# A change to a kernel

A Trainium2 kernel in Tile. Each change is traced through the code before it is run; then its result is given, and at the end why.

## The inputs

From the reference program:

~~~python
D_MODEL = 1024
BATCH = 1
SEQ = 1024
DEPTH = 1
CHUNK = 64
GMLP_BLOCK = 128
GMLP_GROUPS = 4
GMLP_WIDTH = D_MODEL
GMLP_GROUP_DIM = GMLP_WIDTH // GMLP_GROUPS
SB_HEADS = 16
SB_HEAD_DIM = 64
SB_WIDTH = SB_HEADS * SB_HEAD_DIM
SB_QBLOCK = 128
D_FF = 2816
N_BRANCHES = 2
D_IN = 2 * GMLP_WIDTH + 3 * SB_WIDTH + N_BRANCHES * D_MODEL
EPS = 1e-6
kernel_name = "hybrid_gmlp_stickbreaking_macaron_block"
_drawn_inputs = setup_inputs
def setup_inputs(seed: int = 0) -> dict:
    key = jax.random.key(seed)
    ks = jax.random.split(key, 24)
    f32 = jnp.float32
    def nrm(k, shape, fan_in):
        return jax.random.normal(k, shape, f32) * (fan_in ** -0.5)
    def gain(k, shape):
        return 1.0 + 0.05 * jax.random.normal(k, shape, f32)
    L = DEPTH
    return {
        "x": jax.random.normal(ks[0], (BATCH, SEQ, D_MODEL), f32),
        "ff1_norm": gain(ks[1], (L, D_MODEL)),
        "ff1_w_gate": nrm(ks[2], (L, D_MODEL, D_FF), D_MODEL),
        "ff1_w_up": nrm(ks[3], (L, D_MODEL, D_FF), D_MODEL),
        "ff1_w_down": nrm(ks[4], (L, D_FF, D_MODEL), D_FF),
        "mix_norm": gain(ks[5], (L, D_MODEL)),
        "w_in": nrm(ks[6], (L, D_MODEL, D_IN), D_MODEL),
        "b_gate": 0.05 * jax.random.normal(ks[7], (L, N_BRANCHES * D_MODEL), f32),
        "gmlp_ln_g": gain(ks[8], (L, GMLP_GROUPS, GMLP_GROUP_DIM)),
        "gmlp_ln_b": 0.05 * jax.random.normal(ks[9], (L, GMLP_GROUPS, GMLP_GROUP_DIM), f32),
        "gmlp_w_s": nrm(ks[10], (L, GMLP_GROUPS, GMLP_BLOCK, GMLP_BLOCK), GMLP_BLOCK),
        "gmlp_b_s": 1.0 + 0.1 * jax.random.normal(ks[11], (L, GMLP_GROUPS, GMLP_BLOCK), f32),
        "w_branch_a": nrm(ks[12], (L, GMLP_WIDTH, D_MODEL), GMLP_WIDTH),
        "w_branch_b": nrm(ks[13], (L, SB_WIDTH, D_MODEL), SB_WIDTH),
        "w_out": nrm(ks[14], (L, D_MODEL, D_MODEL), D_MODEL),
        "ff2_norm": gain(ks[15], (L, D_MODEL)),
        "ff2_w_gate": nrm(ks[16], (L, D_MODEL, D_FF), D_MODEL),
        "ff2_w_up": nrm(ks[17], (L, D_MODEL, D_FF), D_MODEL),
        "ff2_w_down": nrm(ks[18], (L, D_FF, D_MODEL), D_FF),
        "final_norm": gain(ks[19], (D_MODEL,)),
    }
def setup_inputs(seed=0):
    import zlib
    import numpy as np
    out = dict(_drawn_inputs(seed))
    spreads = {}
    factors = {'b_gate': 5.74, 'gmlp_ln_g': 4.546, 'gmlp_ln_b': 4.081, 'ff2_norm': 3.284}
    for name, (base, spread) in spreads.items():
        noise = np.random.default_rng([zlib.crc32(name.encode()), seed]).standard_normal(out[name].shape)
        drawn = base * np.exp(spread * noise) if base else spread * noise
        out[name] = __import__('jax').numpy.asarray(drawn.astype(out[name].dtype))
    for name, factor in factors.items():
        out[name] = (out[name] * factor).astype(out[name].dtype)
    return out
~~~

## The kernel

This version passes the check below.

~~~python
from contextlib import ExitStack
import concourse.bass as bass
import concourse.tile as tile
from concourse import mybir
from concourse.masks import make_identity
F32 = mybir.dt.float32
F32R = mybir.dt.float32r
AF = mybir.ActivationFunctionType
ALU = mybir.AluOpType
PSUM = bass.MemoryType.PSUM
P = 128
S = 1024
D = 1024
DFF = 2816
NK = D // P
NT = S // P
HALF = 512
NHEAD = 16
HD = 64
EPS = 1e-6
XNF, XNB = 7, 5
GAT = 4
KPB, BTB, WTB, DVB = 3, 6, 3, 4
FCH = 2
C_U, C_V, C_Q, C_K, C_VV, C_GA, C_GB = 0, 1024, 2048, 3072, 4096, 5120, 6144
class Kernel:
    def __init__(self, ctx, tc, a, out):
        self.tc, self.nc, self.a, self.out, self.ctx = tc, tc.nc, a, out, ctx
        pool = lambda name, bufs, **k: ctx.enter_context(tc.tile_pool(name=name, bufs=bufs, **k))
        self.dram = pool("dram", 1, space=bass.MemoryType.DRAM)
        self.const = pool("const", 1)
        self.hp = pool("hp", 4)
        self.wp = pool("wp", 1, reuse_waits="tile")
    def mixer_psum(self, tag, name):
        bufs = {"p0": 3, "p1": 2, "p2": 2, "p3": 1}[tag]
        return self.ps.tile([P, HALF], F32, tag=tag, bufs=bufs, name=name)
    def load_w(self, src, a, b, early=False):
        nc = self.nc
        raw = self.wp.tile([P, 1024], F32, tag="raw", bufs=2, name="raw")
        nc.sync.dma_start(out=raw.rearrange("p (a b) -> p a b", a=a), in_=src)
        hi, lo = (self.wp.tile([P, 1024], F32R, tag="wf", bufs=6, name="wf") for _ in range(2))
        nc.scalar.copy(hi, raw)
        (nc.gpsimd if early else nc.vector).tensor_tensor(lo, raw, hi.bitcast(F32), op=ALU.subtract)
        return hi.rearrange("p (a b) -> p a b", a=a), lo.rearrange("p (a b) -> p a b", a=a)
    def load_cols(self, w, c0, kt0=0, nk=NK, n=P, early=False):
        src = w[kt0 * P:(kt0 + nk) * P, c0:c0 + n].rearrange("(k p) c -> p k c", p=P)
        return self.load_w(src, nk, n, early)
    def mm3(self, ps, lh, ll, rh, rl, first, last):
        mm = self.nc.tensor.matmul
        mm(ps, lhsT=lh, rhs=rh, start=first, stop=False)
        mm(ps, lhsT=lh, rhs=rl, start=False, stop=False)
        mm(ps, lhsT=ll, rhs=rh, start=False, stop=last)
    def split(self, hi, lo, src):
        self.nc.scalar.copy(hi, src)
        self.nc.vector.tensor_tensor(lo, src, hi.bitcast(F32), op=ALU.subtract)
    def proj_t(self, tag, wh, wl, half, rhs=None):
        ps = self.psum(tag, "pj")
        for k in range(NK):
            rh, rl = rhs(k, half) if rhs else (self.h[half][part][:, k, :] for part in range(2))
            self.mm3(ps, wh[:, k, :], wl[:, k, :], rh, rl, k == 0, k == NK - 1)
        return ps
    def proj_halves(self, *ws):
        ps = [self.psum("p0", "pj") for _ in ws]
        for q in range(2):
            qs = slice(q * 256, q * 256 + 256)
            for o, (wh, wl) in zip(ps, ws):
                for k in range(NK):
                    self.mm3(o[:, qs], wh[:, k, :], wl[:, k, :], *(self.h[0][part][:, k, qs] for part in range(2)), k == 0, k == NK - 1)
        return ps
    def utile(self, name, dt=F32, shape=(P, HALF)):
        return self.up.tile(list(shape), dt, tag="u", name=name)
    def gtile(self, name, dt=F32):
        return self.gp.tile([P, HALF], dt, tag="v", bufs=8, name=name)
    def rstd(self, x2, sq):
        nc = self.nc
        ss = self.np_.tile([P, 2], F32, tag="ss", bufs=2, name="ss")
        for i in (1, 0):
            nc.scalar.activation(sq, x2[i], AF.Square, accum_out=ss[:, i:i + 1])
        r = self.np_.tile([P, 2], F32, tag="rs", bufs=2, name="rs")
        nc.vector.tensor_scalar(r[:, 0:1], ss[:, 0:1], ss[:, 1:2], 1.0 / D, op0=ALU.add, op1=ALU.mult)
        nc.vector.tensor_scalar(r[:, 0:1], r[:, 0:1], EPS, None, op0=ALU.add)
        nc.gpsimd.tensor_tensor(r[:, 1:2], r[:, 0:1], self.neghalf, op=ALU.pow)
        return r[:, 1:2]
    def stats(self, x, gain, tiles, shared=True):
        nc = self.nc
        if shared:
            nc.gpsimd.tensor_tensor(tiles[1], x[1], gain[1], op=ALU.mult)
        r = self.rstd(x, tiles[0])
        def scale():
            nc.vector.scalar_tensor_tensor(tiles[0], x[0], r, gain[0], op0=ALU.mult, op1=ALU.mult)
            if shared:
                nc.scalar.activation(tiles[1], tiles[1], AF.Copy, scale=r)
            else:
                nc.vector.scalar_tensor_tensor(tiles[1], x[1], r, gain[1], op0=ALU.mult, op1=ALU.mult)
        return scale
    def normed(self, x, gain, tiles, shared=True):
        self.stats(x, gain, tiles, shared)()
    def gain(self, g):
        t = [self.utile("gain") for _ in range(2)]
        for i in range(2):
            self.nc.sync.dma_start(out=t[i], in_=g[i * HALF:(i + 1) * HALF].partition_broadcast(P))
        return t
    def new_h(self):
        return [[self.hp.tile([P, NK, HALF], F32R, tag="h", name=f"h{half}{part}") for part in range(2)] for half in range(2)]
    def norm_t(self, x, t, gain, h):
        half, c = t // 4, (t % 4) * P
        xns = [self.np_.tile([P, HALF], F32, tag="xn", bufs=XNF, name="xn") for _ in range(2)]
        scale = self.stats(x, gain, xns)
        def finish():
            for i, ps in enumerate(self.transposed(xns)):
                o = [h[half][part][:, i * 4:i * 4 + 4, c:c + P] for part in range(2)]
                self.split(o[0], o[1], ps.rearrange("p (k c) -> p k c", k=4))
        return scale, finish
    def form(self, pool, tag, bufs, src, sub=None):
        f = pool.tile([P, 2, HALF], F32R, tag=tag, bufs=bufs, name=tag)
        self.nc.scalar.copy(f[:, 0, :], src)
        (sub or self.nc.vector.tensor_tensor)(f[:, 1, :], src, f[:, 0, :].bitcast(F32), op=ALU.subtract)
        return f
    def sums(self, tile, a11, a12, a21, a22):
        tt = self.nc.vector.tensor_tensor
        s1, s2, s3, s4 = (tile() for _ in range(4))
        tt(s1, a21, a22, op=ALU.add)
        tt(s2, s1, a11, op=ALU.subtract)
        tt(s3, a11, a21, op=ALU.subtract)
        tt(s4, a12, s2, op=ALU.subtract)
        return s1, s2, s3, s4
    def mm3f(self, ps, lh, ll, rh, rl, first, last):
        mm = self.nc.tensor.matmul
        mm(ps, lhsT=lh, rhs=rh, start=first, stop=False, skip_group_check=True)
        mm(ps, lhsT=lh, rhs=rl, start=False, stop=False, skip_group_check=True)
        mm(ps, lhsT=ll, rhs=rh, start=False, stop=last, skip_group_check=True)
    def transposed(self, xn):
        ps = []
        for x in xn:
            p = self.psum("p2", "nt")
            for k in range(4):
                self.nc.tensor.matmul(p[:, k * P:(k + 1) * P], lhsT=x[:, k * P:(k + 1) * P], rhs=self.ident, is_transpose=True, start=k == 0, stop=True, skip_group_check=True)
            ps.append(p)
        return ps
    def put(self, form, t, src, sub):
        c = (t % 4) * P
        hi, lo = form[:, :, 0, c:c + P], form[:, :, 1, c:c + P]
        r3 = src.rearrange("p (k c) -> p k c", k=4)
        self.nc.scalar.copy(hi, r3)
        sub(lo, r3, hi.bitcast(F32), op=ALU.subtract)
    def first_forms(self):
        return {n: self.hp.tile([P, 4, 2, HALF], F32R, tag="h", name=n) for n in ("B11", "B21")}
    def lo_forms(self, t, xn, T):
        for name, n in zip(("B11", "B21"), self.transposed(xn)):
            self.put(T[name], t, n, self.nc.vector.tensor_tensor)
    def plus(self, ps, sign, form, t):
        c = (t % 4) * P
        for part in range(2):
            self.nc.tensor.matmul(ps, lhsT=self.unit[sign], rhs=form[:, :, part, c:c + P], start=False, stop=True, skip_group_check=True)
    def hi_forms(self, t, xn, T, tmp):
        tt = self.nc.vector.tensor_tensor
        diff = tmp("diff", 2)
        self.nc.gpsimd.tensor_tensor(diff, xn[1], xn[0], op=ALU.subtract)
        b12, b22 = self.transposed(xn)
        d = self.transposed([diff])[0]
        self.put(T["T3"], t, d, tt)
        self.put(T["B22"], t, b22, tt)
        self.plus(b12, -1, T["B11"], t)
        self.put(T["T1"], t, b12, tt)
        def second():
            self.plus(d, 1, T["B11"], t)
            self.put(T["T2"], t, d, tt)
        def third():
            self.plus(d, -1, T["B21"], t)
            self.put(T["T4"], t, d, tt)
        return second, third
    def ffn(self, xsrc, gain_src, wg, wu, wd, before, after, T=None):
        nc, tc, tt = self.nc, self.tc, self.nc.vector.tensor_tensor
        nff, nj, nhead = DFF // P, DFF // P // 2, 4
        ready = T is not None
        scratch = {n: self.dram.tile([nj * P, D], F32, name=f"{self.stage}_{n}") for n in ("a11a12", "s2s1", "s3s4", "a22t4", "t2t1", "t3")}
        def dst(n, j, i=None):
            cs = slice(0, D) if i is None else slice(i * HALF, (i + 1) * HALF)
            return scratch[n][j * P:(j + 1) * P, cs]
        cut = lambda y: [y[:, i * HALF:(i + 1) * HALF] for i in range(2)]
        with ExitStack() as outer:
            fps = outer.enter_context(tc.tile_pool(name="fps", bufs=8, space=PSUM, reuse_waits="tile"))
            self.psum = lambda tag, name: fps.tile([P, HALF], F32, tag="ps", name=name)
            bp, count = None, {"raw": 0, "wf": 0}
            def rawt():
                count["raw"] += 1
                own = bp and count["raw"] % 2 == 0
                return (bp if own else self.wp).tile([P, D], F32, tag="raw", bufs=2, name="raw")
            def wform(src, sub=None):
                count["wf"] += 1
                own = bp and count["wf"] % 4 == 0
                return self.form(bp if own else self.wp, "wf", 2 if own else 6, src, sub)
            right = lambda name, bufs: tc.tile_pool(name=name, bufs=bufs, side="right", reuse_waits="tile")
            with right("tp", 3) as tp, right("pg", 1) as pg:
                T = T or self.first_forms()
                for i, n in enumerate(("T2", "T1", "T3", "T4", "B22")):
                    T[n] = (self.hp if i < 2 else tp).tile([P, 4, 2, HALF], F32R, tag="h", name=n)
                def weights(w, f):
                    r = rawt()
                    nc.sync.dma_start(out=r.rearrange("p (k c) -> p k c", k=NK), in_=w[:, f * P:(f + 1) * P].rearrange("(k p) c -> p k c", p=P))
                    return cut(r)
                def passes(ps, f, right, first, last=True, cs=slice(0, HALF)):
                    for k in range(4):
                        ks = slice(k * P, (k + 1) * P)
                        self.mm3f(ps[:, cs], f[:, 0, ks], f[:, 1, ks], T[right][:, k, 0, cs], T[right][:, k, 1, cs], first and k == 0, last and k == 3)
                def product(ps, src, right, first, last=True):
                    passes(ps, wform(src), right, first, last)
                def head(f, sub=None):
                    gate = weights(wg, f)
                    return [gate, [wform(g, sub) for g in gate], None, None]
                def head_part(h, cs=slice(0, HALF), which=(2, 3)):
                    first = cs.start == 0
                    for n, right in ((2, "B11"), (3, "B21")):
                        if n in which:
                            h[n] = h[n] or self.psum("ps", "pba"[n - 2:n])
                            passes(h[n], h[1][n - 2], right, first, True, cs)
                def head_end(h):
                    gate, _, b, a = h
                    glo = pg.tile([P, HALF], F32, tag="glo", bufs=4, name="glo")
                    nc.scalar.copy(glo, b)
                    tt(glo, a, glo, op=ALU.add)
                    return gate, b, glo
                left = lambda name: tc.tile_pool(name=name, bufs=1, reuse_waits="tile")
                with left("xp") as xp, left("pre") as pre, tc.manual_schedule(engines={mybir.EngineType.PE, mybir.EngineType.SP}):
                    tmp = lambda tag, bufs: pre.tile([P, HALF], F32, tag=tag, bufs=bufs, name=tag)
                    self.np_ = pre
                    gain = xp.tile([P, D], F32, tag="gain", name="gain")
                    x, xn, heads, rest = {}, {}, {}, {}
                    def load(t):
                        x[t] = xp.tile([P, D], F32, tag="xr", bufs=3, name="xr")
                        nc.sync.dma_start(out=x[t], in_=xsrc[t * P:(t + 1) * P, :])
                    def load_gain():
                        nc.sync.dma_start(out=gain, in_=gain_src.partition_broadcast(P))
                    def norm(t):
                        xn[t] = [tmp("xn", 4) for _ in range(2)]
                        self.normed(cut(x[t]), cut(gain), xn[t], t > 1)
                    def new_head(f):
                        heads[f] = head(f, nc.gpsimd.tensor_tensor)
                    def part(f, n, cs=slice(0, HALF)):
                        head_part(heads[f], cs, (n,))
                        if n == 3 and cs.stop == HALF:
                            heads[f] = head_end(heads[f])
                    def first(t):
                        rest[t] = self.hi_forms(t, xn.pop(t), T, tmp)
                    second, third = (lambda t, i=i: rest[t][i]() for i in range(2))
                    if ready:
                        new_head(0)
                        load_gain()
                        load(4), load(5)
                        norm(4)
                        new_head(1)
                        load(6)
                        part(0, 2), part(0, 3)
                    else:
                        load(0), load(1)
                        load_gain()
                        load(2)
                        new_head(0)
                        load(3)
                        new_head(1)
                        q = [slice(i * 256, (i + 1) * 256) for i in range(2)]
                        norm(0), norm(1)
                        self.lo_forms(0, xn.pop(0), T)
                        load(4)
                        norm(2)
                        self.lo_forms(1, xn.pop(1), T)
                        part(0, 2, q[0]), part(0, 3, q[0])
                        load(5)
                        norm(3)
                        self.lo_forms(2, xn.pop(2), T)
                        part(1, 2, q[0]), part(1, 3, q[0])
                        load(6)
                        norm(4)
                        self.lo_forms(3, xn.pop(3), T)
                        part(0, 2, q[1]), part(0, 3, q[1])
                    first(4)
                    load(7)
                    norm(5)
                    if ready:
                        part(1, 2)
                        second(4)
                        new_head(2)
                        part(1, 3)
                    else:
                        part(1, 2, q[1])
                        second(4)
                        new_head(2)
                        part(1, 3, q[1])
                    first(5)
                    norm(6)
                    third(4)
                    new_head(3)
                    part(2, 2)
                    second(5)
                    part(2, 3)
                    first(6)
                    norm(7)
                    third(5)
                    part(3, 2)
                    second(6)
                    part(3, 3)
                    first(7)
                    third(6)
                    second(7)
                    third(7)
                bp = outer.enter_context(left("bp"))
                with tc.tile_pool(name="pa", bufs=1, reuse_waits="tile") as pa:
                    tile = lambda tag, bufs: pa.tile([P, HALF], F32, tag=tag, bufs=bufs, name=tag)
                    def gated(g, u):
                        s = tile("gs", 2)
                        nc.scalar.activation(s, g, AF.Sigmoid)
                        nc.vector.scalar_tensor_tensor(s, g, 0.5, s, op0=ALU.mult, op1=ALU.mult)
                        tt(u, u, s, op=ALU.mult)
                        return u
                    def tail(f, gate, b, glo):
                        a11, a12 = weights(wg, f) if f < nhead else gate
                        a21, a22 = weights(wu, f)
                        s1, s2, s3, s4 = self.sums(lambda: tile("ws", 3), a11, a12, a21, a22)
                        product(b, s2, "T2", False)
                        w = tile("pe", 3)
                        nc.scalar.copy(w, b)
                        d = self.psum("ps", "pd")
                        product(d, s1, "T1", True)
                        product(b, s3, "T3", False)
                        v = tile("pe", 3)
                        nc.scalar.copy(v, b)
                        e = self.psum("ps", "pe")
                        product(e, a22, "T4", True)
                        uhi, ulo = tile("act", 5), tile("act", 5)
                        tt(uhi, d, v, op=ALU.add)
                        product(d, s4, "B22", False)
                        tt(ulo, v, e, op=ALU.subtract)
                        lo = gated(glo, ulo)
                        tt(w, d, w, op=ALU.add)
                        return lo, gated(w, uhi)
                    def pairs():
                        return [pa.tile([P, D], F32, tag="as", bufs=3, name="as") for _ in range(2)]
                    def left_sums(j, a11, a12, a21, a22):
                        s21, s34 = pairs()
                        self.sums(iter((s21[:, HALF:], s21[:, :HALF], s34[:, :HALF], s34[:, HALF:])).__next__, a11, a12, a21, a22)
                        for n, i, y in (("a11a12", 0, a11), ("a11a12", 1, a12), ("a22t4", 0, a22), ("s2s1", None, s21), ("s3s4", None, s34)):
                            nc.sync.dma_start(out=dst(n, j, i), in_=y)
                    def right_sums(j):
                        r = [rawt() for _ in range(2)]
                        for i in range(2):
                            nc.sync.dma_start(out=r[i], in_=wd[(2 * j + i) * P:(2 * j + i + 1) * P, :])
                        (b11, b12), (b21, b22) = cut(r[0]), cut(r[1])
                        t21, t34 = pairs()
                        (t2, t1), (t3, t4) = cut(t21), cut(t34)
                        tt(t1, b12, b11, op=ALU.subtract)
                        tt(t2, b22, t1, op=ALU.subtract)
                        tt(t3, b22, b12, op=ALU.subtract)
                        tt(t4, t2, b21, op=ALU.subtract)
                        for n, i, y in (("t2t1", None, t21), ("t3", 0, t3), ("a22t4", 1, t4)):
                            nc.sync.dma_start(out=dst(n, j, i), in_=y)
                    for f in range(nff):
                        if f not in heads:
                            heads[f] = head(f)
                            head_part(heads[f])
                            heads[f] = head_end(heads[f])
                        out = tail(f, *heads.pop(f))
                        if f % 2 == 0:
                            even = out
                            right_sums(f // 2)
                        else:
                            left_sums(f // 2, even[0], out[0], even[1], out[1])
            with left("px") as px, left("pb") as pb:
                self.np_ = pb
                x = [px.tile([P, D], F32, tag="x", bufs=NT, name="x") for _ in range(NT)]
                xh = lambda t, i: x[t][:, i * HALF:(i + 1) * HALF]
                def pair(src, own=False):
                    r = rawt() if len(src) == 1 and not own else px.tile([P, D], F32, tag="rw", bufs=3, name="rw")
                    for i, y in enumerate(src):
                        o = r if len(src) == 1 else r[:, i * HALF:(i + 1) * HALF]
                        nc.sync.dma_start(out=o if len(y.shape) == 2 else o.rearrange("p (r c) -> p r c", r=2), in_=y)
                    return cut(r)
                def pform(early, src):
                    return wform(src) if early else self.form(pb, "pf", 8, src)
                def step(fl, fr, bank, t, first, last):
                    ts = slice(t * P, (t + 1) * P)
                    self.mm3f(bank, fl[:, 0, ts], fl[:, 1, ts], fr[:, 0, :], fr[:, 1, :], first, last)
                banks = lambda: [self.psum("ps", "pd") for _ in range(4)]
                def two(left, right, A, B, fresh, also=None):
                    for j in range(nj):
                        (la, lb), (ra, rb) = pair(left(j), fresh and j > 3), pair(right(j))
                        early = j < 2 if fresh == "AB" and j < 4 else j % 2 == 0
                        fs = [pform(early, y) for y in (la, ra, lb, rb)]
                        for t in range(4):
                            step(fs[0], fs[1], A[t], t, j == 0 and "A" in fresh, j == nj - 1)
                            step(fs[2], fs[3], B[t], t, j == 0 and "B" in fresh, j == nj - 1)
                        also and also(j)
                A, B = banks(), banks()
                col1 = lambda j: wd[2 * j * P:(2 * j + 2) * P, :HALF].rearrange("(r p) c -> p r c", r=2)
                def load_x(j):
                    if j > 2:
                        nc.sync.dma_start(out=x[j - 3], in_=xsrc[(j - 3) * P:(j - 2) * P, :])
                with tc.manual_schedule(engines={mybir.EngineType.SP}):
                    two(lambda j: [dst("a11a12", j)], lambda j: [col1(j)], A, B, "AB", load_x)
                for t in range(4):
                    tt(xh(t, 0), A[t], xh(t, 0), op=ALU.add)
                    tt(xh(t, 0), B[t], xh(t, 0), op=ALU.add)
                B = banks()
                two(lambda j: [dst("s2s1", j)], lambda j: [dst("t2t1", j)], A, B, "B")
                for t in range(4):
                    tt(xh(t, 1), A[t], xh(t, 1), op=ALU.add)
                    tt(xh(t + 4, 1), B[t], xh(t + 4, 1), op=ALU.add)
                b22 = lambda j: wd[(2 * j + 1) * P:(2 * j + 2) * P, HALF:]
                two(lambda j: [dst("s3s4", j)], lambda j: [dst("t3", j, 0), b22(j)], A, B, "")
                gain = pb.tile([P, D], F32, tag="gain", name="gain")
                nc.sync.dma_start(out=gain, in_=before.partition_broadcast(P))
                for t in range(4):
                    tt(xh(t, 1), B[t], xh(t, 1), op=ALU.add)
                old, A, fs = A, banks(), {}
                def late(n, src):
                    return self.form(pb, "pf", 8, src) if n < 8 else self.form(bp, "wf", 2, src)
                def make(js):
                    for j in js:
                        fs[j] = [late((j - 6) * 2 + i, y) if j >= 6 else wform(y) for i, y in enumerate(pair([dst("a22t4", j)], j % 2))]
                def last(js, ts):
                    for j in js:
                        for t in ts:
                            step(*fs[j], A[t], t, j == 0, j == nj - 1)
                run = lambda f: f and f()
                with tc.manual_schedule(engines={mybir.EngineType.PE, mybir.EngineType.Activation}):
                    scales, turns = [], []
                    def start(t):
                        for q, f in zip((scales, turns), after(t, cut(x[t]), cut(gain))):
                            q.append(f)
                    def scale():
                        scales.pop(0)()
                    make(range(3))
                    start(0)
                    make(range(3, 5))
                    start(1)
                    scale()
                    make(range(5, 8))
                    scale()
                    start(2)
                    make(range(8, nj))
                    scale()
                    for t in range(4):
                        tt(xh(t + 4, 1), old[t], xh(t + 4, 1), op=ALU.add)
                        tt(xh(t + 4, 0), old[t], xh(t + 4, 0), op=ALU.add)
                    last(range(6), range(4))
                    start(3)
                    run(turns.pop(0))
                    for t in range(4):
                        last(range(6, nj), [t])
                        tt(xh(t + 4, 0), xh(t + 4, 0), A[t], op=ALU.subtract)
                        run(turns.pop(0))
                        scale()
                        start(t + 4)
                    scale()
                self.pending = [f for f in turns if f]
    def piece(self, x, act, wds, t, i, tags):
        c = (t % 4) * P
        ps = self.psum(tags[t % 2], "pd")
        for k in range(FCH):
            ah, al = act[k]
            self.mm3(ps, ah[:, c:c + P], al[:, c:c + P], wds[i][0][:, k, :], wds[i][1][:, k, :], k == 0, k == FCH - 1)
        self.nc.vector.tensor_tensor(x[t][i], ps, x[t][i], op=ALU.add)
    def attention(self, ap, ydram):
        nc, w_in = self.nc, self.a["w_in"][0]
        def proj_v(quad):
            units = [self.load_cols(w_in, C_VV + quad * 256, kt0, 4, 256) for kt0 in (0, 4)]
            vt = []
            for t in range(NT):
                if quad == 0 and t and self.pending:
                    self.pending.pop(0)()
                half, c = t // 4, (t % 4) * P
                ps = self.psum("p1", "pv")
                for k in range(NK):
                    wh, wl = units[k // 4]
                    hh, hl = (self.h[half][part][:, k, c:c + P] for part in range(2))
                    self.mm3(ps[:, :256], hh, hl, wh[:, k % 4, :], wl[:, k % 4, :], k == 0, k == NK - 1)
                pool = ap if quad % 2 else self.gp
                v = pool.tile([P, 4, 2, HD], F32R, tag="v", bufs=8, name="v")
                self.split(v[:, :, 0, :], v[:, :, 1, :], ps[:, :256].rearrange("p (h d) -> p h d", h=4))
                vt.append(v)
            return vt
        def proj_qk(pair):
            lo, hi = slice(0, HD), slice(HD, P)
            kl = [ap.tile([P, S], F32R, tag="kl", bufs=3, name="kl") for _ in range(2)]
            q = [ap.tile([P, S], F32R, tag="q", bufs=3, name="q") for _ in range(2)]
            kh = [ap.tile([P, S], F32R, tag="kh", bufs=3, name="kh") for _ in range(2)]
            wh, wl = self.load_cols(w_in, C_Q + pair * P)
            for half in range(2):
                cs = slice(half * HALF, (half + 1) * HALF)
                ps = self.proj_t("p1", wh, wl, half)
                for e, (own, other) in enumerate(((lo, hi), (hi, lo))):
                    self.split(q[e][own, cs], q[e][other, cs], ps[own, :])
            wh, wl = self.load_cols(w_in, C_K + pair * P)
            for half in range(2):
                cs = slice(half * HALF, (half + 1) * HALF)
                ps = self.proj_t("p1", wh, wl, half)
                for e, (own, other) in enumerate(((lo, hi), (hi, lo))):
                    self.split(kh[e][own, cs], kl[e][own, cs], ps[own, :])
                    for k in (kh[e], kl[e]):
                        nc.sync.dma_start(out=k[other, cs].bitcast(F32), in_=k[own, cs].bitcast(F32))
            return [(q[e], kh[e], kl[e]) for e in range(2)]
        def head(hd, q, kh, kl, vt):
            hq = hd % 4
            for c in range(4):
                if c % 2 == 0:
                    av = self.psum("p3", "av")
                wts = []
                for b in (2 * c, 2 * c + 1):
                    kend = (b + 1) * P
                    kp = ap.tile([P, S], F32, tag="kp", bufs=KPB, name="kp")
                    bts = []
                    for s0 in range(0, kend, HALF):
                        n = min(HALF, kend - s0)
                        z = self.psum("p0", "z")
                        nc.tensor.matmul(z[:, :n], lhsT=q[:, b * P:(b + 1) * P], rhs=kh[:, s0:s0 + n], start=True, stop=False)
                        nc.tensor.matmul(z[:, :n], lhsT=q[:, b * P:(b + 1) * P], rhs=kl[:, s0:s0 + n], start=False, stop=True)
                        bt = ap.tile([P, HALF], F32, tag="bt", bufs=BTB, name="bt")
                        nc.scalar.activation(kp[:, s0:s0 + n], z[:, :n], AF.Sigmoid, scale=-(HD ** -0.5))
                        nc.scalar.activation(bt[:, :n], z[:, :n], AF.Sigmoid, scale=HD ** -0.5)
                        bts.append(bt)
                    dk = kp[:, b * P:kend]
                    db = bts[-1][:, (b % 4) * P:(b % 4 + 1) * P]
                    for d, fill in ((dk, 1.0), (db, 0.0)):
                        nc.gpsimd.affine_select(d, d, pattern=[[-1, P]], compare_op=ALU.is_gt, fill=fill, base=0, channel_multiplier=1)
                    rev = kp[:, 0:kend][:, ::-1]
                    nc.vector.tensor_tensor_scan(rev, rev, rev, 1.0, op0=ALU.mult, op1=ALU.bypass)
                    for i, bt in enumerate(bts):
                        n = min(HALF, kend - 1 - i * HALF)
                        eng = nc.vector if i == 1 and b >= DVB else nc.gpsimd
                        eng.tensor_tensor(bt[:, :n], bt[:, :n], kp[:, i * HALF + 1:i * HALF + 1 + n], op=ALU.mult)
                    wts.append(bts)
                ac = (c % 2) * 256
                for j0 in range(0, 2 * c + 2, 2):
                    diag = j0 == 2 * c
                    n = 384 if diag else 512
                    tr = self.psum("p2", "tr")
                    for jj in range(2):
                        j = j0 + jj
                        for bb in range(2):
                            if diag and jj == 1 and bb == 0:
                                continue
                            o = jj * 256 + bb * P - (P if diag and jj == 1 else 0)
                            nc.tensor.transpose(tr[:, o:o + P], wts[bb][j // 4][:, (j % 4) * P:(j % 4 + 1) * P], self.ident)
                    wt = ap.tile([P, 2, HALF], F32R, tag="wt", bufs=WTB, name="wt")
                    self.split(wt[:, 0, :n], wt[:, 1, :n], tr[:, :n])
                    for jj in range(2):
                        lhs = vt[j0 + jj][:, hq].rearrange("p t d -> p (t d)")
                        o0 = P if diag and jj == 1 else 0
                        for part in range(2):
                            nc.tensor.matmul(
                                av[:, ac + o0:ac + 256], lhsT=lhs, rhs=wt[:, part, jj * 256:jj * 256 + 256 - o0],
                                start=j0 + jj + part == 0, stop=diag and jj == 1 and part == 1,
                            )
                if c % 2 == 1:
                    cs = slice((c // 2) * HALF, (c // 2 + 1) * HALF)
                    y = ap.tile([P, HALF], F32, tag="y", bufs=2, name="y")
                    nc.scalar.copy(y, av)
                    for part in range(2):
                        nc.sync.dma_start(out=ydram[part * D + hd * HD:part * D + (hd + 1) * HD, cs], in_=y[part * HD:(part + 1) * HD, :])
        with self.tc.manual_schedule(engines={mybir.EngineType.PE}):
            vts = {0: proj_v(0)}
        qk = {0: proj_qk(0)}
        npair = NHEAD // 2
        for pair in range(npair):
            for e in range(2):
                head(2 * pair + e, *qk[pair][e], vts[pair // 2])
            if pair % 2 == 1 and pair + 1 < npair:
                vts[pair // 2 + 1] = proj_v(pair // 2 + 1)
            if pair + 1 < npair:
                qk[pair + 1] = proj_qk(pair + 1)
    def gmlp(self, bs):
        nc, a, w_in = self.nc, self.a, self.a["w_in"][0]
        def uv_part(g):
            lg = self.utile("lg", F32, (P, 2, 256))
            nc.sync.dma_start(out=lg[:, 0, :], in_=a["gmlp_ln_g"][0, g].partition_broadcast(P))
            nc.sync.dma_start(out=lg[:, 1, :], in_=a["gmlp_ln_b"][0, g].partition_broadcast(P))
            units = [self.load_cols(w_in, C_V + g * 256, kt0, 4, 256) for kt0 in (0, 4)]
            vl, ut = [], {}
            for b in range(NT):
                if b == 4:
                    u_part(g, 0, ut)
                ps = self.psum("p1", "pv")
                half, c = b // 4, (b % 4) * P
                for k in range(NK):
                    wh, wl = units[k // 4]
                    hh, hl = (self.h[half][part][:, k, c:c + P] for part in range(2))
                    self.mm3(ps[:, :256], hh, hl, wh[:, k % 4, :], wl[:, k % 4, :], k == 0, k == NK - 1)
                vg = self.np_.tile([P, 256], F32, tag="xn", bufs=XNB, name="vg")
                nc.scalar.activation(vg, ps[:, :256], AF.Gelu)
                st = self.np_.tile([P, 6], F32, tag="st", bufs=2, name="st")
                nc.vector.bn_stats(st, vg)
                mv = self.np_.tile([P, 4], F32, tag="mv", bufs=2, name="mv")
                nc.vector.bn_aggr(mv[:, 0:2], st)
                nc.vector.tensor_scalar(mv[:, 2:3], mv[:, 1:2], EPS, None, op0=ALU.add)
                nc.gpsimd.tensor_tensor(mv[:, 3:4], mv[:, 2:3], self.neghalf, op=ALU.pow)
                nc.vector.tensor_scalar(vg, vg, mv[:, 0:1], mv[:, 3:4], op0=ALU.subtract, op1=ALU.mult)
                nc.vector.tensor_tensor(vg, vg, lg[:, 0, :], op=ALU.mult)
                nc.vector.tensor_tensor(vg, vg, lg[:, 1, :], op=ALU.add)
                v = self.utile("vl", F32R, (P, 2, 256))
                self.split(v[:, 0, :], v[:, 1, :], vg)
                vl.append(v)
            u_part(g, 1, ut)
            return vl, ut
        def u_part(g, i, ut):
            wh, wl = self.load_cols(w_in, C_U + g * 256 + i * P)
            for half in range(2):
                ps = self.proj_t("p0", wh, wl, half)
                ut[i, half] = self.utile("ut")
                nc.scalar.activation(ut[i, half], ps, AF.Gelu)
        def mixing(g):
            raw = self.np_.tile([P, P], F32, tag="xn", bufs=XNB, name="wsraw")
            nc.sync.dma_start(out=raw, in_=a["gmlp_w_s"][0, g])
            ps = self.psum("p2", "wst")
            nc.tensor.transpose(ps[:, :P], raw, self.ident)
            wt = self.utile("wm", F32R, (P, 2, P))
            self.split(wt[:, 0, :], wt[:, 1, :], ps[:, :P])
            nc.vector.memset(wt[64:P, :, 0:64].bitcast(F32), 0.0)
            return wt
        pa = {}
        for g in range(4):
            wm = mixing(g)
            vl, ut = uv_part(g)
            ya = {}
            for half in range(2):
                for i in range(2):
                    ps = self.psum("p2", "sm")
                    for b in range(4):
                        vh, vlo = (vl[half * 4 + b][:, part, i * P:(i + 1) * P] for part in range(2))
                        self.mm3(ps[:, b * P:(b + 1) * P], vh, vlo, wm[:, 0, :], wm[:, 1, :], True, True)
                    pv = ps.rearrange("p (b t) -> p b t", b=4)
                    nc.vector.tensor_tensor(pv, pv, bs[:, g:g + 1, :].broadcast_to([P, 4, P]), op=ALU.add)
                    nc.vector.tensor_tensor(ps, ps, ut[i, half], op=ALU.mult)
                    ya[i, half] = self.utile("yah", F32R), self.utile("yal", F32R)
                    self.split(*ya[i, half], ps)
            for c in range(2):
                wh, wl = self.load_cols(a["w_branch_a"][0], c * HALF, 2 * g, 2, HALF)
                for d in range(4 * c, 4 * c + 4):
                    ds = slice((d - 4 * c) * P, (d - 4 * c + 1) * P)
                    for half in range(2):
                        ps = self.psum("p0", "pa")
                        for i in range(2):
                            self.mm3(ps, wh[:, i, ds], wl[:, i, ds], *ya[i, half], i == 0, i == 1)
                        if g == 0:
                            pa[d, half] = self.utile("pa")
                            nc.vector.tensor_copy(pa[d, half], ps)
                        else:
                            nc.vector.tensor_tensor(pa[d, half], ps, pa[d, half], op=ALU.add)
        return pa
    def run(self):
        nc, tc, a, ctx = self.nc, self.tc, self.a, self.ctx
        self.ident = self.const.tile([P, P], F32, name="ident")
        make_identity(nc, self.ident)
        self.unit = {sign: self.const.tile([P, P], F32R, name=name) for sign, name in ((1, "plus"), (-1, "minus"))}
        for sign, u in self.unit.items():
            nc.vector.tensor_scalar(u, self.ident, float(sign), None, op0=ALU.mult)
        self.bgate = self.const.tile([P, 16], F32, name="bgate")
        self.neghalf = self.const.tile([P, 1], F32, name="neghalf")
        nc.vector.memset(self.neghalf, -0.5)
        xmid = self.dram.tile([S, D], F32, name="xmid")
        xres = self.dram.tile([S, D], F32, name="xres")
        ydram = self.dram.tile([2 * D, S], F32, name="ydram")
        w_in = a["w_in"][0]
        self.stage = "f1"
        hm = self.new_h()
        def after(t, x, gain):
            for i in range(2):
                nc.sync.dma_start(out=xmid[t * P:(t + 1) * P, i * HALF:(i + 1) * HALF], in_=x[i])
            return self.norm_t(x, t, gain, hm)
        self.ffn(a["x"][0], a["ff1_norm"][0], a["ff1_w_gate"][0], a["ff1_w_up"][0], a["ff1_w_down"][0], a["mix_norm"][0], after)
        self.h = hm
        with ExitStack() as mixer:
            pool = lambda name, bufs, **k: mixer.enter_context(tc.tile_pool(name=name, bufs=bufs, reuse_waits="tile", **k))
            self.gp, self.ps = pool("gp", 8), pool("ps", 2, space=PSUM)
            self.psum = self.mixer_psum
            T = self.mixer(xmid, xres, ydram)
        self.stage = "f2"
        def after3(t, x, gain):
            xo = [self.np_.tile([P, HALF], F32, tag="xn", bufs=XNF, name="xo") for _ in range(2)]
            scale = self.stats(x, gain, xo)
            def finish():
                scale()
                for i in range(2):
                    nc.sync.dma_start(out=self.out[0, t * P:(t + 1) * P, i * HALF:(i + 1) * HALF], in_=xo[i])
            return finish, None
        self.ffn(xres, a["ff2_norm"][0], a["ff2_w_gate"][0], a["ff2_w_up"][0], a["ff2_w_down"][0], a["final_norm"], after3, T)
    def mixer(self, xmid, xres, ydram):
        nc, tc, a = self.nc, self.tc, self.a
        w_in = a["w_in"][0]
        bgate = self.bgate
        nc.sync.dma_start(out=bgate, in_=a["b_gate"][0].rearrange("(c p) -> p c", p=P))
        with tc.tile_pool(name="attn", bufs=2, reuse_waits="tile") as ap:
            self.attention(ap, ydram)
        with tc.tile_pool(name="u2", bufs=42, reuse_waits="tile") as self.up, tc.tile_pool(name="np2", bufs=3, reuse_waits="tile") as self.np_:
            def gate(col, row, d, tag="p0", early=False):
                gh, gl = self.load_cols(w_in, col + d * P)
                out = []
                for half in range(2):
                    ps = self.proj_t(tag, gh, gl, half)
                    out.append(self.gtile("gate") if early else self.utile("gate"))
                    nc.scalar.activation(out[half], ps, AF.Sigmoid, bias=bgate[:, row + d:row + d + 1])
                return out
            ga = {d: gate(C_GA, 0, d, "p1", True) for d in range(GAT)}
            bs = self.utile("bs", F32, (P, 4, P))
            nc.sync.dma_start(out=bs.rearrange("p g t -> p (g t)"), in_=a["gmlp_b_s"][0].rearrange("g t -> (g t)").partition_broadcast(P))
            ma = self.gmlp(bs)
            for d in range(NK):
                g = ga.pop(d) if d in ga else gate(C_GA, 0, d, "p1", True)
                for half in range(2):
                    nc.vector.tensor_tensor(ma[d, half], ma[d, half], g[half], op=ALU.mult)
            gb = {}
            yb = [[], None]
            def load_y(k, half, hi, lo):
                raw = [self.np_.tile([P, HALF], F32, tag="xn", bufs=XNB, name="yraw") for _ in range(2)]
                for part in range(2):
                    nc.sync.dma_start(out=raw[part], in_=ydram[part * D + k * P:part * D + (k + 1) * P, half * HALF:(half + 1) * HALF])
                nc.vector.tensor_tensor(raw[0], raw[0], raw[1], op=ALU.add)
                self.split(hi, lo, raw[0])
            for d in range(NK):
                gb[d, 0], gb[d, 1] = gate(C_GB, NK, d, "p0", d < NK // 2)
                yb[0].append((self.utile("ybh", F32R), self.utile("ybl", F32R)))
                load_y(d, 0, *yb[0][d])
            yb[1] = [self.hp.tile([P, NK, HALF], F32R, tag="h", name=f"yb{part}") for part in range(2)]
            for k in range(NK):
                load_y(k, 1, *(yb[1][part][:, k, :] for part in range(2)))
            yrhs = lambda k, half: yb[0][k] if half == 0 else (yb[1][part][:, k, :] for part in range(2))
            m = {}
            for d in range(NK):
                wh, wl = self.load_cols(a["w_branch_b"][0], d * P)
                for half in range(2):
                    ps = self.proj_t("p0", wh, wl, half, yrhs)
                    nc.vector.tensor_tensor(ps, ps, gb[d, half], op=ALU.mult)
                    nc.vector.tensor_tensor(ps, ps, ma[d, half], op=ALU.add)
                    mh, ml = self.utile("mh", F32R), (self.gtile if d < NK // 2 else self.utile)("ml", F32R)
                    self.split(mh, ml, ps)
                    m[d, half] = mh, ml
            x = [[None, None] for _ in range(NT)]
            for t in range(NT):
                for i in range(2):
                    x[t][i] = self.utile("x")
                    nc.sync.dma_start(out=x[t][i], in_=xmid[t * P:(t + 1) * P, i * HALF:(i + 1) * HALF])
            gain = self.gain(a["ff2_norm"][0])
            T = self.first_forms()
            xn = {}
            def after2(t):
                for i in range(2):
                    nc.sync.dma_start(out=xres[t * P:(t + 1) * P, i * HALF:(i + 1) * HALF], in_=x[t][i])
                if t < 4:
                    xn[t] = [self.utile("xn") for _ in range(2)]
                    self.normed(x[t], gain, xn[t])
            with tc.manual_schedule(engines={mybir.EngineType.PE}):
                for half in range(2):
                    for c0 in range(0, NK, FCH):
                        wds = [self.load_cols(a["w_out"][0], i * HALF, c0, FCH, HALF) for i in range(2)]
                        ts = range(4 * half, 4 * half + 4)
                        act = [m[c0 + k, half] for k in range(FCH)]
                        if c0 + FCH < NK:
                            for i in range(2):
                                for n, t in enumerate(ts):
                                    self.piece(x, act, wds, t, i, ("p0", "p1"))
                                    if half == 1 and c0 == 0 and n % 2:
                                        self.lo_forms(2 * i + n // 2, xn[2 * i + n // 2], T)
                        else:
                            for t in ts:
                                for i in range(2):
                                    self.piece(x, act, wds, t, i, ("p1", "p1"))
                                after2(t)
        return T
_INS = [
    "x", "ff1_norm", "ff1_w_gate", "ff1_w_up", "ff1_w_down", "mix_norm", "w_in", "b_gate", "gmlp_ln_g", "gmlp_ln_b",
    "gmlp_w_s", "gmlp_b_s", "w_branch_a", "w_branch_b", "w_out", "ff2_norm", "ff2_w_gate", "ff2_w_up", "ff2_w_down",
    "final_norm",
]
def kernel(**inputs):
    import numpy as np
    import concourse.bacc as bacc
    from concourse.bass_utils import run_bass_kernel_spmd
    nc = bacc.Bacc("TRN2", target_bir_lowering=False, num_devices=1)
    arrays, args = {}, {}
    for name in _INS:
        v = np.ascontiguousarray(inputs[name])
        arrays[f"in_{name}_dram"] = v
        args[name] = nc.dram_tensor(f"in_{name}_dram", v.shape, mybir.dt.from_np(v.dtype), kind="ExternalInput").ap()
    out = nc.dram_tensor("out_dram", (1, S, D), F32, kind="ExternalOutput").ap()
    with tile.TileContext(nc, schedule_with_timeline_sim=True) as tc, ExitStack() as ctx:
        Kernel(ctx, tc, args, out).run()
    r = run_bass_kernel_spmd(nc, [arrays], core_ids=[0])
    return r.results[0]["out_dram"]
~~~

## The check

Each version is built for the chip and then run in the instruction-level simulator with its race detector on. The run must end, and the outputs must be finite and agree with the reference within bounds. A version can fail by a data race, a semaphore race, a deadlock, NaN or inf, wrong values, a read of memory that it has not written, or a refusal by the build. The simulator fills memory that was never written with NaN and refuses most reads of bytes that still belong to an earlier tile. Tile gives a tile its slot at its first write; tiles of one tag take their slots in the order in which the code first writes them, while other ready work may be reordered; a deadlock over slots is found when the kernel is built. The race detector takes semaphore waits and drains, with what follows from them, as order. Queue order serves between TensorE's matmuls and transposes, except in the row-tile case below; on another engine it does not order a compute instruction's write after an earlier compute instruction's read, whatever the distance. It also counts as data races, when nothing orders them, two engines on one PSUM bank and 32-partition quadrant, reads included; two matmuls from different row tiles of one tiling mode into one bank and quadrant; and two Pool instructions in which different Q7 cores both read or both write the same 16 partitions, the cores being counted from each operand's start partition. A wait on an engine's compute instruction covers its earlier compute instructions. Most reads of SBUF or PSUM bytes last written under another tensor's name are refused, padding included.

## Change 1, to the kernel above

~~~diff
--- before.py
+++ after.py
@@ -221,7 +221,7 @@
                     tt(glo, a, glo, op=ALU.add)
                     return gate, b, glo
                 left = lambda name: tc.tile_pool(name=name, bufs=1, reuse_waits="tile")
-                with left("xp") as xp, left("pre") as pre, tc.manual_schedule(engines={mybir.EngineType.PE, mybir.EngineType.SP}):
+                with left("xp") as xp, left("pre") as pre, tc.manual_schedule(engines={mybir.EngineType.PE, mybir.EngineType.SP, mybir.EngineType.Activation}):
                     tmp = lambda tag, bufs: pre.tile([P, HALF], F32, tag=tag, bufs=bufs, name=tag)
                     self.np_ = pre
                     gain = xp.tile([P, D], F32, tag="gain", name="gain")
~~~

### Trace

1. The diff has one hunk. In `ffn`, the `with left("xp") as xp, left("pre") as pre, tc.manual_schedule(engines={PE, SP})` block gains `mybir.EngineType.Activation`. No tile, tag, shape, bank, index or operand changes. What changes is which engines keep the code's order: ScalarE instructions inside this block now issue as written, as PE and SP already do. The block runs twice, for stage f1 (`ready` False) and f2 (`ready` True).

2. The fault this can cause is a cycle: an ACT instruction placed early in the code that waits, through a slot or data, on something later in ACT's, PE's or SP's order. In purely sequential code, data dependencies point backwards. Slot waits also point backwards if each release belongs to a tile whose last access is earlier in the code than the new tile's first write. So the question is whether any slot in the block is needed before the previous holder's last use in code order.

3. Tag "raw", 2 slots in `wp` (`bp` is None here). `weights` writes raw by SP DMA; `head` makes two `wform`s from it, but returns `gate` as well, and `tail` reads `gate` when `f >= nhead`; for `f < nhead` it reloads. Last use in f1 of raw for head 0 is thus `wform`, within `new_head(0)`. `new_head(2)` takes slot 0 after both forms of head 0 were read. `head_end` returns `gate` but makes no access. Releases point backwards.

4. Tag "wf", 6 slots, two per head. f1: head 0 takes 0,1; head 1 takes 2,3; head 2 takes 4,5; head 3 takes 0,1, whose last readers are `part(0, 3, q[1])`, before `first(4)`. `new_head(3)` comes after `third(4)`, well later. f2: `part(0,3)` likewise precedes it. ACT's `form` copy for head 3 waits on PE work issued earlier in the code. Backwards again.

5. PSUM `fps`, 8 bufs of tag "ps". f1 at first: `lo_forms(0)` takes 2, released by `put`. `part(0,2)`, `part(0,3)` take 2, held to q[1]. Head 1 takes 2 held to `part(1,3,q[1])`. Tile first writes are in code order.
At `first(4)`: head 0 has b held (a released by `head_end`, b lives until `tail`), so b0, b1, a1 = 3 held; `first` takes b12, b22, d = 3, total 6, with d held to `third(4)`. After `part(1,3)`: b0, b1, d4 held = 3. `first(5)`: 3 more gives 6, then b0, b1, d4, d5 = 4. `third(4)` drops d4: 3. `part(2,2)` gives 4, `part(2,3)` 5, then a drops: 4. `first(6)` peaks at 7, leaving b0,b1,b2,d5,d6 = 5; `third(5)`: 4. `part(3,2)`, `part(3,3)`: 6, then 5. `first(7)` peaks at 8, just fits, then 6. No wait points forward.

6. Tag "xn" in `pre`, 4 slots = two tokens. f1: `norm(0), norm(1)` take four; `lo_forms(0)` reads xn[0] before `norm(2)`; `lo_forms(1)` before `norm(3)`. `norm(4)` follows `lo_forms(2)`. `first(4)` pops before `norm(5)`, with `lo_forms(3)` earlier still; `norm(6)` follows `first(5)`. "diff" has 2 slots, used inside `hi_forms`. "glo" has 4, one per head 0..3, each held until `tail`: exactly four. "xr" has 3: `load(3)` stands before `norm(0)` in f1. Is this a forward wait on SP? The tile x[3] needs x[0]'s slot, last read by `norm(0)` later in the code.

7. On step 6's question: SP order was already fixed: load(0), load(1), gain, load(2), raw(0), load(3), raw(1). load(3) waits for `norm(0)`; raw for head 1 follows it on SP. With ACT ordered, `new_head(1)`'s copies precede `norm(0)`'s Square on ACT. ACT: head 0 copies, head 1 copies, then Square of x[0]. The head 1 copies read raw(1), loaded by SP after load(3). load(3) waits for release of x[0], whose readers include ACT's `Square` in `rstd` and the DVE scale. So: Square(x0) behind copy(raw 1) on ACT; copy(raw 1) behind DMA raw(1); that behind load(3) on SP; load(3) behind Square(x0).

8. Does `load(3)` truly need x[0]'s slot? `xp.tile(... tag="xr", bufs=3)`: x[0], x[1], x[2] fill three slots, and first writes in code order put x[3] behind them. None is free before a norm; `norm(1)` and `norm(2)` also follow on ACT. Before, ACT could be reordered so `Square` of x[0] came ahead of head 1's copies, which closed the loop harmlessly. Now the cycle is complete on every schedule.

9. f2: load(4), load(5), load(6) fill three; load(7) follows `norm(4)`. No cycle there, but f1 is scheduled first. Forecast: the build finds no issuable instruction in f1's first block: a deadlock over slots.

Verdict before the run: it deadlocks (chance of passing: 4 in 100).

### Result

The version deadlocked.

~~~text
DeadlockException: Deadlock detected!
Tile xr_131 (needed by I-132, InstDMACopy from kernel.py::231) is waiting for a slot of tag 'xr' (without tag= or offset=, a tile's tag is its name) of pool 'xp' (bufs=3); all of that tag's slots are held by xr_116, xr_118, xr_121.
If the tiles on a line above must be live at the same time, raise bufs= for their tag or give some of them another tag.
  line 783, in kernel: with tile.TileContext(nc, schedule_with_timeline_sim=True) as tc, ExitStack() as ctx:
~~~

## Trying a fix

Steps 7 and 8 found this cycle: `xr_131` is `x[3]`, written by I-132 from `load(3)`, and `xr_116`, `xr_118` and `xr_121` are `x[0]` to `x[2]`. The repair must place `load(3)` behind `norm(0)`, so that `raw` for head 1 no longer queues behind it.

~~~diff
--- before.py
+++ after.py
@@ -257,8 +257,9 @@
                         load(2)
                         new_head(0)
-                        load(3)
                         new_head(1)
                         q = [slice(i * 256, (i + 1) * 256) for i in range(2)]
-                        norm(0), norm(1)
+                        norm(0)
+                        load(3)
+                        norm(1)
                         self.lo_forms(0, xn.pop(0), T)
                         load(4)
~~~

SP now loads `raw` for head 1 without waiting on `x[0]`, so ScalarE reaches the Square of `norm(0)`, and `load(3)` waits only on earlier code. The later loads already follow the norms that free their slots. No tile or count changes. The remaining risk is a second cycle hidden by the first, perhaps at the PSUM peak of eight in `first(7)`; the slot releases there all point backwards, so a pass is likely. Chance of passing: 90 in 100.

The patched version passed the check.

The run confirms that moving `load(3)` behind `norm(0)` cures the fault, with ScalarE still in code order, though the patched version was not run on a chip. It gives up only the place of `load(3)` ahead of head 1's `raw` on SP. "The repair must place `load(3)` behind `norm(0)`" is too strong: between `new_head(1)` and `norm(0)` the ring is open too. No other `load` needs moving.

## Why change 1 failed

The deciding rule comes from the code and the message: fixed order on two engines must not close a ring with a slot wait. Before the change the same loads stood in the same order on SP, but ScalarE was free in this block, so the Square of `norm(0)` could be issued ahead of head 1's copies.

On a chip. The build stops while the instructions are being ordered, so no program exists and nothing reaches a chip.

The trace in hindsight. The forecast was right, and by the real cause. Step 7 decided it by setting the ScalarE order beside the SP order, and step 8 settled that no `xr` slot is free before a norm. The words "closed the loop harmlessly" in step 8 are wrong: with ScalarE free, the Square could come first and no loop was closed; the step's conclusion holds. The bank counts of step 5 recount for f1 to peaks of 6, 6, 7 and 8 at `first(4)` to `first(7)`, within the 8 of `fps`. Step 9's claim that f2 has no ring could not be tested in the failing build; the patched version, which leaves the f2 branch as it was, passed with it.

To carry over. When another engine is put into a `manual_schedule`, list the orders of all the engines it fixes and check that these orders, the data waits and the slot waits together close no ring. Here that means that no load waiting for a slot may stand on SP ahead of data that ScalarE must consume before it reaches an instruction on which that slot's release depends.
